# A change to a kernel

A Trainium2 kernel in Tile. Each change is traced through the code before it is run; then its result is given, and at the end why.

## The inputs

From the reference program:

~~~python
D_MODEL = 1024
BATCH = 1
SEQ = 256
DEPTH = 2
CTX_LEN = 256
GRID_W = 64
N_EVEN = (DEPTH + 1) // 2
N_ODD = DEPTH // 2
RMS_EPS = 1e-6
ADA_STD = 0.5 * D_MODEL ** -0.5
A_HEADS = 4
A_DK = 128
A_DV = 128
A_CHUNK = 64
A_WIDTH = A_HEADS * A_DV
B_GROUPS = 4
B_CH = 128
B_CHUNK = 128
B_WIDTH = B_GROUPS * B_CH
MIX_WIDTH = A_WIDTH + B_WIDTH
EVEN_IN = 3 * A_HEADS * A_DK + 2 * A_WIDTH + 2 * B_WIDTH
C_HEADS = 8
C_NOPE = 128
C_ROPE = 64
C_V = 128
C_QRANK = 384
C_KVRANK = 256
C_IN = C_QRANK + C_KVRANK + C_ROPE
Q_BLOCK = 128
ROPE_THETA = 10000.0
ATTN_SCALE = (C_NOPE + C_ROPE) ** -0.5
M_GROUPS = 4
M_PER_GROUP = 8
M_EXPERTS = M_GROUPS * M_PER_GROUP
M_TOPK = 2
M_FF = 512
M_ROWS = 256
kernel_name = 'hybrid_hgrn2_gmlp_mla_hmoe_dit'
_drawn_inputs = setup_inputs
def setup_inputs(seed: int = 0) -> dict:
    key = jax.random.key(seed)
    ks = iter(jax.random.split(key, 32))
    nrm = lambda shape, s: jax.random.normal(next(ks), shape, jnp.float32) * s
    gain = lambda shape: 1.0 + nrm(shape, 0.01)
    D = D_MODEL
    return {
        'x': nrm((BATCH, SEQ, D), 1.0),
        'c': nrm((BATCH, D), 1.0),
        'ctx': nrm((BATCH, CTX_LEN, D), 1.0),
        'c_ctx': nrm((D,), 1.0),
        'ada_w': nrm((DEPTH, D, 6 * D), ADA_STD),
        'ada_b': nrm((DEPTH, 6 * D), 0.01),
        'norm_mix_g': gain((DEPTH, D)),
        'norm_ffn_g': gain((DEPTH, D)),
        'ev_w_in': nrm((N_EVEN, D, EVEN_IN), D ** -0.5),
        'ev_lb_logits': nrm((N_EVEN + 1, A_HEADS * A_DK), 0.1),
        'ev_onorm_g': gain((N_EVEN, A_DV)),
        'ev_sgu_g': gain((N_EVEN, B_WIDTH)),
        'ev_w_s': nrm((N_EVEN, B_GROUPS, B_CHUNK, B_CHUNK), B_CHUNK ** -0.5),
        'ev_b_s': 1.0 + nrm((N_EVEN, B_GROUPS, B_CHUNK), 0.01),
        'ev_w_out': nrm((N_EVEN, MIX_WIDTH, D), MIX_WIDTH ** -0.5),
        'od_w_in': nrm((N_ODD, D, C_IN), D ** -0.5),
        'od_q_norm_g': gain((N_ODD, C_QRANK)),
        'od_w_uq': nrm((N_ODD, C_QRANK, C_HEADS * (C_NOPE + C_ROPE)), C_QRANK ** -0.5),
        'od_kv_norm_g': gain((N_ODD, C_KVRANK)),
        'od_w_ukv': nrm((N_ODD, C_KVRANK, C_HEADS * (C_NOPE + C_V)), C_KVRANK ** -0.5),
        'od_w_out': nrm((N_ODD, C_HEADS * C_V, D), (C_HEADS * C_V) ** -0.5),
        'moe_w_r1': nrm((DEPTH, D, M_GROUPS), D ** -0.5),
        'moe_b_r1': nrm((DEPTH, M_GROUPS), 0.01),
        'moe_w_r2': nrm((DEPTH, M_GROUPS, D, M_PER_GROUP), D ** -0.5),
        'moe_b_r2': nrm((DEPTH, M_GROUPS, M_PER_GROUP), 0.01),
        'moe_w_gu': nrm((DEPTH, M_EXPERTS, D, 2 * M_FF), D ** -0.5),
        'moe_w_dn': nrm((DEPTH, M_EXPERTS, M_FF, D), M_FF ** -0.5),
        'final_g': gain((D,)),
    }
def setup_inputs(seed=0):
    import zlib
    import numpy as np
    out = dict(_drawn_inputs(seed))
    spreads = {}
    factors = {'ctx': 2.858,
     'ada_b': 3.233,
     'norm_mix_g': 6.736,
     'norm_ffn_g': 5.628,
     'ev_lb_logits': 3.142,
     'ev_onorm_g': 8.0,
     'ev_sgu_g': 8.0,
     'ev_b_s': 8.0,
     'od_q_norm_g': 22.312,
     'od_kv_norm_g': 37.821,
     'moe_b_r1': 7.78,
     'moe_b_r2': 8.0,
     'final_g': 38.539}
    for name, (base, spread) in spreads.items():
        noise = np.random.default_rng([zlib.crc32(name.encode()), seed]).standard_normal(out[name].shape)
        drawn = base * np.exp(spread * noise) if base else spread * noise
        out[name] = __import__('jax').numpy.asarray(drawn.astype(out[name].dtype))
    for name, factor in factors.items():
        out[name] = (out[name] * factor).astype(out[name].dtype)
    return out
~~~

## The kernel

This version passes the check below. Parts that the changes do not touch are left out, as marked.

~~~python
from contextlib import ExitStack
import concourse.bass as bass
import concourse.tile as tile
from concourse import mybir
F32 = mybir.dt.float32
BF = mybir.dt.bfloat16
F32R = mybir.dt.float32r
I32 = mybir.dt.int32
AF = mybir.ActivationFunctionType
OP = mybir.AluOpType
AX = mybir.AxisListType
PSUM = bass.MemoryType.PSUM
DRAM = bass.MemoryType.DRAM
D = 1024
EPS = 1e-6
KC = 8
NE = 32
CAP = 64
GC = 2.0 * 0.7978845608028654 * 0.044715
def body(ctx, tc, I, out, dbg=None, stop=None):
    nc = tc.nc
    dbg = dbg or {}
    def open_wxa(l, n):
        wst = ExitStack()
        return wst, [wst.enter_context(tc.tile_pool(name=f"wxa{l}", bufs=n, side="right", reuse_waits="tile"))] * n
    consts = ctx.enter_context(tc.tile_pool(name="consts", bufs=1))
    wpa = ctx.enter_context(tc.tile_pool(name="wpa", bufs=2))
    wpb = ctx.enter_context(tc.tile_pool(name="wpb", bufs=2))
    dram = ctx.enter_context(tc.tile_pool(name="dram", bufs=1, space=DRAM))
    sm = ctx.enter_context(tc.tile_pool(name="sm", bufs=2))
    mm = nc.tensor.matmul
    tp = nc.tensor.transpose
    act = nc.scalar.activation
    V = nc.vector
    def dump(name, t):
        if name in dbg:
            nc.gpsimd.dma_start(dbg[name], t)
    nc.scalar.preload_act_table_set("natural_log_exp_and_others")
    crow = sm.tile([40, 128], F32, name="crow", bufs=1)
    for i, (src, n) in enumerate(((I["c"][0], 8), (I["c_ctx"], 8), (I["norm_mix_g"][0], 8), (I["ada_b"][0, 0:2 * D], 16))):
        nc.sync.dma_start(crow[8 * i:8 * i + n, :], src.rearrange("(k p) -> k p", p=128))
    xc = consts.tile([128, 4, D], F32, name="xc")
    for t in range(4):
        src = I["x"][0] if t < 2 else I["ctx"][0]
        nc.sync.dma_start(xc[:, t, :], src[(t % 2) * 128:(t % 2 + 1) * 128, :])
    jp = consts.tile([128, 128], F32, name="jp")
    nc.gpsimd.iota(jp, pattern=[[1, 128]], base=0, channel_multiplier=-1, allow_small_or_imprecise_dtypes=True)
    iota64 = consts.tile([128, CAP], F32, name="iota64")
    nc.gpsimd.iota(iota64, pattern=[[1, CAP]], base=0, channel_multiplier=0, allow_small_or_imprecise_dtypes=True)
    ident = consts.tile([128, 128], F32, name="ident")
    V.tensor_scalar(ident, jp, 0.0, None, op0=OP.is_equal)
    before = consts.tile([128, 128], BF, name="before")
    V.tensor_scalar(before, jp, 0.0, None, op0=OP.is_gt)
    ones = consts.tile([128, 128], BF, name="ones")
    V.memset(ones, 1.0)
    class Ps:
        def __init__(self, st, name, nacc, nbt, nad=0):
            self.pool = st.enter_context(tc.tile_pool(name=name, bufs=1, space=PSUM, reuse_waits="tile"))
            self.n = {"mm": nacc, "bt": nbt, "ad": nad}
        def __call__(self, tag, shape=(128, 512)):
            return self.pool.tile(list(shape), F32, name=tag, bufs=self.n[tag])
    def sigmoid_of(e, bound=True):
        if bound:
            V.tensor_scalar(e, e, 1.0e19, None, op0=OP.min)
        act(e, e, AF.Ln, bias=1.0)
        act(e, e, AF.Exp, scale=-1.0)
    def rsqrt(ss, n, inv):
        v = sm.tile([128, 8], F32, name="rs_v", bufs=4)[:, :n]
        y = sm.tile([128, 8], F32, name="rs_y", bufs=6)[:, :n]
        a = sm.tile([128, 8], F32, name="rs_a", bufs=4)[:, :n]
        V.tensor_scalar(v, ss, inv, EPS, op0=OP.mult, op1=OP.add)
        act(y, v, AF.Ln)
        act(y, y, AF.Exp, scale=-0.5)
        V.tensor_tensor(a, y, y, op=OP.mult)
        V.tensor_tensor(a, a, v, op=OP.mult)
        V.tensor_scalar(a, a, -0.5, 1.5, op0=OP.mult, op1=OP.add)
        V.tensor_tensor(y, y, a, op=OP.mult)
        return y
    def rstd_of(t, width, inv):
        ss = sm.tile([128, 1], F32, name="ss", bufs=4)
        junk = sm.tile([128, D], BF, name="junk", bufs=1)[:, :width]
        act(junk, t, AF.Square, accum_out=ss)
        return rsqrt(ss, 1, inv)
    def split(src, H, L):
        act(H, src, AF.Copy)
        V.tensor_tensor(L, src, H, op=OP.subtract)
    def mm3(out, lh, ll, rh, rl, start, stop):
        mm(out, lh, rh, start=start, stop=False, skip_group_check=True)
        mm(out, lh, rl, start=False, stop=False, skip_group_check=True)
        mm(out, ll, rh, start=False, stop=stop, skip_group_check=True)
    def bcast_row(pool, src, n, name, **kw):
        t = pool.tile([128, n], F32, name=name, **kw)
        nc.gpsimd.dma_start(t, bass.AP(tensor=src.tensor, offset=src.offset, ap=[[0, 128], [1, n]]))
        return t
    class Router:
        def __init__(self, l, NT, rs, cp, Q):
            self.l, self.NT, self.cp, self.Q = l, NT, cp, Q
            self.hs = [None] * NT
            wr = self.wr = cp.tile([128, KC, 36], F32, name="wr")
# ... lines 100 to 102 left out
            br = self.br = cp.tile([128, 36], F32, name="br")
# ... lines 104 to 108 left out
            self.io8 = cp.tile([128, 8], F32, name="io8")
            iota(self.io8, [[1, 8]], 0, 0)
            self.thr = cp.tile([128, 8], F32, name="thr")
            iota(self.thr, [[128, 8]], CAP, 0)
            self.cm = rs.tile([128, NT, 32], F32, name="cm")
            self.wsel = rs.tile([128, NT, 32], F32, name="wsel")
            self.nb = rs.tile([128, 32], F32, name="nb")
            self.nx = rs.tile([128, 1], I32, name="nx")
            self.lg = cp.tile([128, NT, 36], F32, name="lg")
        def tile(self, t, hs, A, S):
            cp, Q = self.cp, self.Q
            h2 = cp.tile([128, D], F32, name="h2", bufs=2)
            V.scalar_tensor_tensor(h2, xc[:, t, :], rstd_of(xc[:, t, :], D, 1.0 / D), A, op0=OP.mult, op1=OP.mult)
            V.tensor_tensor(h2, h2, S, op=OP.add)
            if t == 0:
                dump(f"h2_{self.l}", h2)
            h2T = cp.tile([128, KC, 128], F32, name="h2T", bufs=2)
            hv = h2.rearrange("t (p k) -> t k p", k=KC)
            for kk in range(2):
                p = Q("bt", (128, 4, 128))
                for k in range(4):
                    tp(p[:, k, :], hv[:, kk * 4 + k, :], ident)
                act(h2T[:, kk * 4:kk * 4 + 4, :], p, AF.Copy)
            pl = Q("bt")
            for k in range(KC):
                mm(pl[:, 0:36], h2T[:, k, :], self.wr[:, k, :], start=k == 0, stop=k == KC - 1)
            V.tensor_tensor(self.lg[:, t, :], pl[:, 0:36], self.br, op=OP.add)
            self.hs[t] = hs
            split(h2, hs[:, 0, :], hs[:, 1, :])
        def finish(self):
            NT, cp, Q, lg, l = self.NT, self.cp, self.Q, self.lg, self.l
            def small(shape, name, dt=F32):
                return cp.tile([128, NT] + shape, dt, name=name)
            def first_hot(x, m, n, name):
                q = small([n], name)
                V.tensor_tensor(q, x, m[:, :, None].to_broadcast([128, NT, n]), op=OP.is_equal)
                V.scalar_tensor_tensor(q, q, -16.0, self.io8[:, None, 0:n].to_broadcast([128, NT, n]),
                                       op0=OP.mult, op1=OP.add)
                mn = small([], name + "m")
                V.tensor_reduce(mn, q, axis=AX.X, op=OP.min)
                V.tensor_tensor(q, q, mn[:, :, None].to_broadcast([128, NT, n]), op=OP.is_equal)
                return q
            dump(f"lg{l}", lg)
# ... lines 152 to 156 left out
            V.tensor_tensor(pr, lg[:, :, 4:36].rearrange("p t (g e) -> p t g e", g=4),
                            gh[:, :, :, None].to_broadcast([128, NT, 4, 8]), op=OP.mult)
            l2 = small([8], "l2")
            V.tensor_reduce(l2, pr.rearrange("p t g e -> p t e g"), axis=AX.X, op=OP.add)
# ... lines 161 to 169 left out
            M = small([4, 8], "M")
            for t in range(NT):
                V.tensor_tensor(E2[:, t], gh[:, t, :, None].to_broadcast([128, 4, 8]),
                                h2h[:, t, None, :].to_broadcast([128, 4, 8]), op=OP.mult)
                V.tensor_tensor(M[:, t], gh[:, t, :, None].to_broadcast([128, 4, 8]),
                                h1[:, t, None, :].to_broadcast([128, 4, 8]), op=OP.mult)
            M = M.rearrange("p t g e -> p t (g e)")
            E2 = E2.rearrange("p t g e -> p t (g e)")
# ... lines 178 to 181 left out
            V.tensor_copy(Mb, M)
            prk = Q("bt", (128, 5, 32))
            for t in range(NT):
                mm(prk[:, t, :], before, Mb[:, t, :], start=t == 0, stop=t == 0, skip_group_check=True)
                for u in range(t):
                    mm(prk[:, t, :], ones, Mb[:, u, :], start=False, stop=u == t - 1, skip_group_check=True)
            for u in range(NT):
                mm(prk[:, 4, :], ones, Mb[:, u, :], start=False, stop=u == NT - 1, skip_group_check=True)
            cm = self.cm
            V.scalar_tensor_tensor(cm, prk[:, 0:NT, :], 1.0, M, op0=OP.add, op1=OP.mult)
            V.tensor_scalar(cm, cm, -1.0, None, op0=OP.add)
            dump(f"cm{l}", cm)
            nbm = cp.tile([128, 32, 8], F32, name="nbm")
            V.tensor_copy(nbm, prk[:, 4, :, None].to_broadcast([128, 32, 8]))
            V.tensor_tensor(nbm, nbm, self.thr[:, None, :].to_broadcast([128, 32, 8]), op=OP.is_gt)
            V.tensor_reduce(self.nb, nbm, axis=AX.X, op=OP.add)
            nxf = cp.tile([128, 1], F32, name="nxf")
            V.tensor_reduce(nxf, self.nb, axis=AX.X, op=OP.add)
            V.tensor_copy(self.nx, nxf)
            ge = small([4], "gex")
            V.tensor_tensor(ge, l1, gm[:, :, None].to_broadcast([128, NT, 4]), op=OP.subtract)
            act(ge, ge, AF.Exp)
            gs = small([], "gs")
# ... lines 205 to 214 left out
            V.tensor_tensor(m2, gs, m2, op=OP.mult)
            V.tensor_tensor(E1, E1, gs[:, :, None].to_broadcast([128, NT, 32]), op=OP.mult)
            V.tensor_tensor(E2, E2, m2[:, :, None].to_broadcast([128, NT, 32]), op=OP.mult)
            V.tensor_tensor(self.wsel, E1, E2, op=OP.add)
    def load(src, pool):
        r = []
        for i in range(2):
            w = pool.tile([128, 4, src.shape[1]], F32, name="w")
            nc.sync.dma_start(w, src[i * 512:(i + 1) * 512, :].rearrange("(k p) n -> p k n", p=128))
            r.append(w)
        return r
    mod = dram.tile([2, 6, 2, D], F32, name="mod")
    def even_layer(HL, main):
        pst = ExitStack()
        P = Ps(pst, "ps0", 4, 3, 1)
        W_in, W_out = I["ev_w_in"][0], I["ev_w_out"][0]
        with ExitStack() as st:
            ep = st.enter_context(tc.tile_pool(name="early", bufs=1))
            mp = st.enter_context(tc.tile_pool(name="mix0", bufs=1))
            cst = ep.tile([128, KC, 32], F32, name="cst")
            V.memset(cst, 0.0)
            pc = P("bt")
            tp(pc[:, 0:40], crow, ident[0:40, 0:40])
            ce = ep.tile([128, 40], F32, name="ce")
            act(ce[:, 0:16], pc[:, 0:16], AF.Exp, scale=-1.0)
# ... lines 240 to 242 left out
            V.tensor_copy(ce[:, 16:40], pc[:, 16:40])
            gmix, bcol = ce[:, 16:24], ce[:, 24:40]
            sbi = ep.tile([24, 24, 2], F32, name="sbi")
            nc.gpsimd.iota(sbi, pattern=[[1, 24], [0, 2]], base=0, channel_multiplier=-1,
                           allow_small_or_imprecise_dtypes=True)
            V.tensor_scalar(sbi, sbi, 0.0, None, op0=OP.is_equal)
            blk = ep.tile([128, 128], F32, name="blk")
# ... lines 250 to 253 left out
            for nm, op in (("inc0", OP.is_ge), ("inc1", OP.is_le), ("sfx0", OP.is_lt), ("sfx1", OP.is_gt)):
                tri[nm] = ep.tile([128, 128], F32, name=nm)
                V.scalar_tensor_tensor(tri[nm], jp, 0.0, blk, op0=op, op1=OP.mult)
            adab = ep.tile([24, 512], F32, name="adab")
            nc.gpsimd.dma_start(adab, I["ada_b"].rearrange("l (c n) -> (l c) n", n=512))
            gain = ep.tile([128, 3, 2, 128], F32, name="gain")
            V.memset(gain, 0.0)
            gains = {(1, 1): 0, (0, 4): 1, (1, 4): 2}
            for (l, g), i in gains.items():
                src = I["norm_mix_g" if g == 1 else "norm_ffn_g"][l]
                for j in range(4):
                    nc.gpsimd.dma_start(gain[32 * j:32 * j + 2, i], bass.AP(tensor=src.tensor, offset=src.offset + j * 128,
                                                                            ap=[[0, 2], [512, 2], [1, 128]]))
            def ada_load(l, c, pool):
                return load(I["ada_w"][l][:, c * 512:(c + 1) * 512], pool)
            def ada_chunk(l, c, w, cols=None):
                g, half = divmod(c, 2)
                pa = P("ad")
                for k in range(KC):
                    for j in range(4):
                        mm(pa[32 * j:32 * j + 32, 0:128], cst[:, k, :], w[k // 4][:, k % 4, j * 128:(j + 1) * 128],
                           start=k == 0, stop=cols is not None and k == KC - 1, skip_group_check=True)
                r = ep.tile([128, 128], F32, name="ada_r", bufs=2)
                if cols is not None:
                    act(r, pa[:, 0:128], AF.Copy)
                    tp(cols[:, c, :], r, ident)
                    return
                for j in range(4):
                    mm(pa[32 * j:32 * j + 2, 0:128], sbi[:, l * 12 + c, :], adab[:, j * 128:(j + 1) * 128],
                       start=False, stop=True, skip_group_check=True)
                if (l, g) in gains:
                    V.scalar_tensor_tensor(r, pa[:, 0:128], 1.0, gain[:, gains[l, g], half], op0=OP.add, op1=OP.mult)
                else:
                    act(r, pa[:, 0:128], AF.Copy)
                for j in range(4):
                    nc.gpsimd.dma_start(mod[l, g, :, half * 512 + j * 128:half * 512 + (j + 1) * 128],
                                        r[32 * j:32 * j + 2, :])
            hH = [HL.tile([128, KC, 256], F32R, name=f"hH{c}") for c in range(2)]
            hL = [HL.tile([128, KC, 256], F32R, name=f"hL{c}") for c in range(2)]
            rst = ExitStack()
            rp = rst.enter_context(tc.tile_pool(name="raw", bufs=5, side="right", reuse_waits="tile"))
            first = [ada_load(0, c, rp if c < 2 else (wpb, rp)[c == 3]) for c in range(4)]
            ahead = [load(W_in[:, 2048:2560], wpa)]
            raws = [mp.tile([128, 4, 512], F32, name=n) for n in ("sg", "catO")]
            raw = [raws[k // 4][:, k % 4, :] for k in range(KC)]
            dg = rp.tile([128, 4, 128], F32, name="diag", bufs=1)
            for t in range(4):
                V.tensor_scalar(dg[:, t, :], ident, rstd_of(xc[:, t, :], D, 1.0 / D), None, op0=OP.mult)
            for k in range(KC):
# ... lines 303 to 306 left out
                if k % 2:
                    act(raw[k], p, AF.Copy)
                else:
                    V.tensor_copy(raw[k], p)
            pcol = P("mm", (128, 4, 128))
            for c in range(4):
                ada_chunk(0, c, first[c], pcol)
            cols = ep.tile([128, 2, 2, 4, 2], F32, name="cols")
            pv_ = pcol.rearrange("p (g h) (b x) -> p g h b x", g=2, x=32)
            for g in range(2):
                for hf in range(2):
                    V.tensor_tensor(cols[:, g, hf], pv_[:, g, hf, :, 0:2],
                                    bcol[:, g * 8 + hf * 4:g * 8 + hf * 4 + 4, None].to_broadcast([128, 4, 2]), op=OP.add)
            cols = cols.rearrange("p g h b c -> p g (h b) c")
            V.scalar_tensor_tensor(cols[:, 1], cols[:, 1], 1.0, gmix[:, :, None].to_broadcast([128, KC, 2]),
                                   op0=OP.add, op1=OP.mult)
            def modulated(k):
                for c in range(2):
                    cs_ = slice(256 * c, 256 * c + 256)
                    V.tensor_scalar(raw[k][:, cs_], raw[k][:, cs_], cols[:, 1, k, c:c + 1], cols[:, 0, k, c:c + 1],
                                    op0=OP.mult, op1=OP.add)
                    split(raw[k][:, cs_], hH[c][:, k, :], hL[c][:, k, :])
            def tok(a, k, t):
                return a[t // 2][:, k, (t % 2) * 128:(t % 2 + 1) * 128]
            def load_head(h, pool):
                r = []
                for i in range(2):
                    w = pool.tile([128, 4, 4, 128], F32, name="w")
                    for part in range(4):
                        nc.sync.dma_start(w[:, :, part, :],
                                          W_in[i * 512:(i + 1) * 512, part * 512 + h * 128:part * 512 + (h + 1) * 128]
                                          .rearrange("(k p) n -> p k n", p=128))
                    r.append(w)
                return r
            todo = [(0, c) for c in range(4, 12)] + [(1, c) for c in range(12)]
            adaq = []
            def ada_ahead():
                if todo:
                    l, c = todo.pop(0)
                    adaq.append((l, c, ada_load(l, c, wpb)))
            def between(k, nxt):
                if k in (0, 2, 4) and adaq:
                    ada_chunk(*adaq.pop(0))
                    ada_ahead()
                if k == 4 and nxt is not None:
                    ahead.append(nxt())
            def proj(aH, aL, nxt, pre=None):
                w = ahead.pop(0)
                acc = [P("mm") for _ in range(4)]
                for k in range(KC):
                    if pre is not None:
                        pre(k)
                    WH = mp.tile([128, 512], F32R, name="WH", bufs=4)
                    WL = mp.tile([128, 512], F32R, name="WL", bufs=4)
                    split(w[k // 4][:, k % 4, :], WH, WL)
                    for t in range(4):
                        mm3(acc[t], tok(aH, k, t), tok(aL, k, t), WH, WL, k == 0, k == KC - 1)
                    between(k, nxt)
                return acc
            def evac(t, dst, p):
                act(dst, p, AF.Copy) if t % 2 else V.tensor_copy(dst, p)
            ada_ahead()
            acc = proj(hH, hL, lambda: load_head(0, wpa), modulated)
            rst.close()
            gst = ExitStack()
            gp = gst.enter_context(tc.tile_pool(name="gla", bufs=1, side="right", reuse_waits="tile"))
            l0 = bcast_row(gp, I["ev_lb_logits"][0], 512, "qT", bufs=2)
            l1 = bcast_row(gp, I["ev_lb_logits"][1], 512, "qT", bufs=2)
            lb = mp.tile([128, 512], F32, name="lb")
            olb = mp.tile([128, 512], F32, name="olb")
            ong = bcast_row(mp, I["ev_onorm_g"][0], 128, "ong")
            sgug = bcast_row(mp, I["ev_sgu_g"][0], 512, "sgug")
            bsr = mp.tile([4, 128], F32, name="bsr")
            nc.gpsimd.dma_start(bsr, I["ev_b_s"][0])
            wsr = gp.tile([128, 4, 128], F32, name="o2")
            nc.gpsimd.dma_start(wsr, I["ev_w_s"][0].rearrange("g t s -> t g s"))
            sg = mp.tile([128, 4, 512], F32, name="sg")
            for t in range(4):
                evac(t, sg[:, t, :], acc[t])
            for t in range(4):
                e = mp.tile([128, 512], F32, name="ge", bufs=2)
# ... lines 388 to 390 left out
                sv_ = sg[:, t, :].rearrange("p (h c) -> p h c", h=4)
                nc.gpsimd.tensor_tensor(sv_, sv_, ong[:, None, :].to_broadcast([128, 4, 128]), op=OP.mult)
            pws = P("bt")
            for g in range(4):
                tp(pws[:, g * 128:(g + 1) * 128], wsr[:, g, :], ident)
            wsT = mp.tile([128, 4, 128], F32, name="wsT")
            V.tensor_copy(wsT.rearrange("p g t -> p (g t)"), pws)
            pbs = P("bt")
            tp(pbs[:, 0:4], bsr, ident[0:4, 0:4])
            bsc = mp.tile([128, 4], F32, name="bsc")
            V.tensor_copy(bsc, pbs[:, 0:4])
            lm = gp.tile([128, 512], F32, name="o2")
# ... lines 403 to 412 left out
            for d in range(2):
                am[d] = gp.tile([128, 4, 128], F32, name=f"am{d}")
                nc.gpsimd.memset(am[d], 0.0)
            H = {}
            def head_proj(h, nxt):
                w = ahead.pop(0)
                acc = [P("mm") for _ in range(4)]
                for k in range(KC):
                    WH = mp.tile([128, 512], F32R, name="WH", bufs=4)
                    WL = mp.tile([128, 512], F32R, name="WL", bufs=4)
                    split(w[k // 4][:, k % 4].rearrange("p a n -> p (a n)"), WH, WL)
                    for t in range(4):
                        mm3(acc[t], tok(hH, k, t), tok(hL, k, t), WH, WL, k == 0, k == KC - 1)
                    between(k, nxt)
                q = gp.tile([128, 4, 128], F32, name="q")
                f = gp.tile([128, 4, 2, 128], F32, name="f", bufs=2)
                v = gp.tile([128, 4, 128], F32, name="v", bufs=2)
                for t in range(4):
                    act(f[:, t].rearrange("p a n -> p (a n)"), acc[t][:, 128:384], AF.Exp, scale=-1.0)
                    V.tensor_copy(q[:, t, :], acc[t][:, 0:128])
                    V.tensor_copy(v[:, t, :], acc[t][:, 384:512])
                pq = P("bt")
                for t in range(4):
                    tp(pq[:, t * 128:(t + 1) * 128], q[:, t, :], ident)
                qT = gp.tile([128, 512], F32, name="qT", bufs=2)
                act(qT, pq, AF.Copy)
                H[h] = (qT, f, v)
            catO = mp.tile([128, 4, 512], F32, name="catO")
            def gla(h):
# ... lines 442 to 445 left out
                sigmoid_of(ff)
                V.tensor_tensor(f8, f8, olb[:, None, hs].to_broadcast([128, 8, 128]), op=OP.mult)
                V.tensor_tensor(f8, f8, lb[:, None, hs].to_broadcast([128, 8, 128]), op=OP.add)
                lf = gp.tile([128, 4, 2, 128], F32, name="lf")
                act(lf.rearrange("p t d n -> p (t d n)"), ff, AF.Ln)
# ... lines 451 to 453 left out
                for d in range(2):
                    pb = P("bt")
                    for t in range(4):
                        mm(pb[:, t * 128:(t + 1) * 128], lf[:, t, d, :], tri[f"inc{d}"], start=True, stop=True)
                    eb = gp.tile([128, 512], F32, name=f"eb{d}")
                    act(eb, pb, AF.Exp)
                    kd[d] = gp.tile([128, 512], F32, name=f"kd{d}")
                    act(kd[d], pb, AF.Exp, scale=-1.0)
                    dec[d] = gp.tile([128, 8], F32, name=f"dec{d}")
                    off = 63 if d == 0 else 0
                    V.tensor_copy(dec[d], eb[:, off:512:64])
                    qd[d] = eb
                    V.tensor_tensor(eb, qT, eb, op=OP.mult)
                    pk = P("bt")
                    for t in range(4):
                        tp(pk[:, t * 128:(t + 1) * 128], kk[:, t, d, :], ident)
                    V.tensor_tensor(kd[d], kd[d], pk, op=OP.mult)
                    px = P("bt", (128, 4, 128))
                    mm(px, tri[f"sfx{d}"], lf[:, :, d, :], start=True, stop=True)
                    kt[d] = gp.tile([128, 4, 128], F32, name=f"kt{d}")
                    act(kt[d], px, AF.Exp)
                    nc.gpsimd.tensor_tensor(kt[d], kt[d], kk[:, :, d, :], op=OP.mult)
                for d in range(2):
                    psc = P("bt", (128, 4, 128))
                    for t in range(4):
                        mm(psc[:, t, :], kd[d][:, t * 128:(t + 1) * 128], qd[d][:, t * 128:(t + 1) * 128],
                           start=True, stop=True)
                    V.copy_predicated(am[d], tri[f"inc{d}"].bitcast(I32)[:, None, :].to_broadcast([128, 4, 128]), psc)
                order = {0: [(2, 0), (2, 1), (3, 0), (3, 1), (0, 0), (0, 1), (1, 0), (1, 1)],
                         1: [(3, 1), (3, 0), (2, 1), (2, 0), (1, 1), (1, 0), (0, 1), (0, 0)]}
                for d in range(2):
                    S[d] = gp.tile([128, 7, 128], F32, name=f"S{d}")
                    pd = [P("bt", (128, 4, 128)) for _ in range(2)]
                    for i in range(7):
                        t, hf = order[d][i]
                        sl = slice(64 * hf, 64 * hf + 64)
                        mm(pd[hf][:, i // 2, :], kt[d][sl, t, :], v[sl, t, :], start=True, stop=True)
                    for i in range(7):
                        t, hf = order[d][i]
                        if i == 0:
                            V.tensor_copy(S[d][:, 0, :], pd[hf][:, 0, :])
                        else:
                            V.scalar_tensor_tensor(S[d][:, i, :], S[d][:, i - 1, :], dec[d][:, t * 2 + hf:t * 2 + hf + 1],
                                                   pd[hf][:, i // 2, :], op0=OP.mult, op1=OP.add)
                po = P("bt", (128, 4, 128))
                for t in range(4):
                    mm(po[:, t, :], am[0][:, t, :], v[:, t, :], start=t == 0, stop=False, skip_group_check=True)
                    mm(po[:, t, :], am[1][:, t, :], v[:, t, :], start=False, stop=False, skip_group_check=True)
                for i in range(1, 8):
                    for d in range(2):
                        t, hf = order[d][i]
                        mm(po[64 * hf:64 * hf + 64, t, :], qd[d][:, t * 128 + 64 * hf:t * 128 + 64 * hf + 64],
                           S[d][:, i - 1, :], start=False, stop=i == 7, skip_group_check=True)
                o2 = gp.tile([128, 4, 128], F32, name="o2")
                act(o2, po, AF.Square)
                ss = sm.tile([128, 8], F32, name="ssh", bufs=2)
                V.tensor_reduce(ss[:, 0:4], o2, axis=AX.X, op=OP.add)
                rstd = rsqrt(ss[:, 0:4], 4, 1.0 / 128)
                V.tensor_tensor(o2, po, rstd[:, :, None].to_broadcast([128, 4, 128]), op=OP.mult)
                V.tensor_tensor(o2, o2, sg[:, :, hs], op=OP.mult)
                pt = P("bt")
                for t in range(4):
                    tp(pt[:, t * 128:(t + 1) * 128], o2[:, t, :], ident)
                act(catO[:, h, :], pt, AF.Copy)
            def gelu(dst, z):
                a = mp.tile([128, 512], F32, name="ge", bufs=2)
                act(a, z, AF.Square)
                V.scalar_tensor_tensor(a, a, 1.0 / 0.044715, z, op0=OP.add, op1=OP.mult)
                V.tensor_scalar(a, a, -43.0 / GC, None, op0=OP.max)
                act(a, a, AF.Exp, scale=-GC)
                sigmoid_of(a, bound=False)
                V.tensor_tensor(dst, a, z, op=OP.mult)
            cH, cL = [], []
            def cat_split(k):
                for c in range(2):
                    if k < 4:
                        split(catO[:, k, 256 * c:256 * c + 256], cH[c][:, k, :], cL[c][:, k, :])
                    else:
                        s_ = sv[:, 2 * c:2 * c + 2, (k - 4) * 128:(k - 3) * 128]
                        d_ = [a[c][:, k, :].rearrange("p (t n) -> p t n", t=2) for a in (cH, cL)]
                        split(s_, *d_)
            head_proj(0, lambda: load_head(1, wpa))
            for h in range(1, 4):
                gla(h - 1)
                head_proj(h, (lambda: load(W_in[:, 3072:3584], wpa)) if h == 3 else (lambda: load_head(h + 1, wpa)))
            gla(3)
            acc = proj(hH, hL, lambda: load(W_in[:, 2560:3072], wpa))
            sv = mp.tile([128, 4, 512], F32, name="sv")
            for t in range(4):
                evac(t, sv[:, t, :], acc[t])
            for t in range(4):
                gv = mp.tile([128, 512], F32, name="gv", bufs=2)
                gelu(gv, sv[:, t, :])
                bst = sm.tile([128, 6], F32, name="bst")
                V.bn_stats(bst, gv)
                mv = sm.tile([128, 2], F32, name="mv")
# ... lines 550 to 552 left out
                V.tensor_tensor(gv, gv, sgug, op=OP.mult)
                pv = P("bt", (128, 4, 128))
                for g in range(4):
                    mm(pv[:, g, :], wsT[:, g, :], gv[:, g * 128:(g + 1) * 128], start=True, stop=True)
                V.tensor_tensor(sv[:, t].rearrange("p (g c) -> p g c", g=4), pv,
                                bsc[:, :, None].to_broadcast([128, 4, 128]), op=OP.add)
            acc = proj(hH, hL, lambda: load(W_out[:, 0:512], wpa))
            zu = mp.tile([128, 4, 512], F32, name="sg")
            for t in range(4):
                evac(t, zu[:, t, :], acc[t])
            ahead.append(load(W_out[:, 512:1024], wpb))
            cH += [HL.tile([128, KC, 256], F32R, name=f"hH{c}") for c in range(2)]
            cL += [HL.tile([128, KC, 256], F32R, name=f"hL{c}") for c in range(2)]
            for t in range(4):
                gu = mp.tile([128, 512], F32, name="gv", bufs=2)
                gelu(gu, zu[:, t, :])
                V.tensor_tensor(gu, gu, sv[:, t, :], op=OP.mult)
                pt = P("bt", (128, 4, 128))
                for g in range(4):
                    tp(pt[:, g, :], gu[:, g * 128:(g + 1) * 128], ident)
                evac(t, sv[:, t].rearrange("p (g c) -> p g c", g=4), pt)
            w = ahead.pop(0)
            acc0 = [P("mm") for _ in range(4)]
            for k in range(KC):
                cat_split(k)
                WH = mp.tile([128, 512], F32R, name="WH", bufs=4)
                WL = mp.tile([128, 512], F32R, name="WL", bufs=4)
# ... lines 580 to 583 left out
        rs = main.enter_context(tc.tile_pool(name="rs0", bufs=1, reuse_waits="tile"))
        wst, wxa = open_wxa(0, 6)
        with ExitStack() as st:
            cp = st.enter_context(tc.tile_pool(name="out0", bufs=1, reuse_waits="tile"))
            R = Router(0, 4, rs, cp, P)
            def residual(t, half, p):
                hs = slice(half * 512, (half + 1) * 512)
                if t % 2 == 0:
                    g_ = mod[0, 2, t // 2]
                    gates[half] = cp.tile([128, 512], F32, name="gate", bufs=2)
                    nc.gpsimd.dma_start(gates[half], bass.AP(tensor=g_.tensor, offset=g_.offset + half * 512,
                                                             ap=[[0, 128], [1, 512]]))
                y = cp.tile([128, 512], F32, name="ymix", bufs=2)
                V.tensor_tensor(y, p, gates[half], op=OP.mult)
                (V if half else nc.gpsimd).tensor_tensor(xc[:, t, hs], xc[:, t, hs], y, op=OP.add)
            gates = {}
            for t in range(4):
                residual(t, 0, acc0[t])
            rows, w = {}, ahead[0]
            for c in range(2):
                rows[c] = (bcast_row(cp, mod[0, 4, c], D, "rA"), bcast_row(cp, mod[0, 3, c], D, "rS"))
                tiles = (2 * c, 2 * c + 1)
                acc = {t: P("mm") for t in tiles}
                for k in range(KC):
                    WH = cp.tile([128, 512], F32R, name="WH", bufs=3)
                    WL = cp.tile([128, 512], F32R, name="WL", bufs=3)
# ... lines 610 to 612 left out
                for t in tiles:
                    residual(t, 1, acc[t])
                    R.tile(t, HL.tile([128, 2, D], F32R, name=("hH0", "hL0", "hH1", "hL1")[t]), *rows[c])
# ... lines 616 to 618 left out
    def moe(R, wxa, nwb, ahead=None):
        l, NT, cm, wsel, nb, nx, hs = R.l, R.NT, R.cm, R.wsel, R.nb, R.nx, R.hs
        with ExitStack() as st:
            mo = st.enter_context(tc.tile_pool(name=f"moe{l}", bufs=1, reuse_waits="tile"))
            Q = Ps(st, f"psm{l}", 4, 2, 2)
            gate = [bcast_row(mo, mod[l, 5, c], D, f"gt{c}") for c in range(NT // 2)]
            bst_ = ExitStack()
            wxb = bst_.enter_context(tc.tile_pool(name=f"wxb{l}", bufs=nwb, reuse_waits="tile"))
            slots = [wpa] * 2 + [wpb] * 2 + wxa + [wxb] * nwb
            cnt = [0]
            def wtile():
                pool = slots[cnt[0] % len(slots)]
                cnt[0] += 1
                return pool.tile([128, 2, D], F32, name="w")
            def load(src, n):
                r = []
                for i in range(n):
                    w = wtile()
                    nc.sync.dma_start(w, src[i * 256:(i + 1) * 256, :].rearrange("(k p) n -> p k n", p=128))
                    r.append(w)
                return r
            def gather(places, weights, io):
                a = places.shape[2]
                P = mo.tile([128, NT, 128], F32R, name="P", bufs=2)
# ... lines 643 to 645 left out
                G = [Q("mm") for _ in range(2)]
# ... lines 647 to 651 left out
                Pw = mo.tile([128, NT, 128], F32, name="Pw")
                V.tensor_tensor(Pw.rearrange("p t (a n) -> p t a n", a=a), Pv.bitcast(F32),
                                weights[:, :, :, None].to_broadcast([128, NT, a, 128 // a]), op=OP.mult)
                Gs = mo.tile([128, 8, 128], F32, name="Gs")
                for c in range(2):
                    act(Gs[:, 4 * c:4 * c + 4].rearrange("p j n -> p (j n)"), G[c], AF.Copy)
                xT = mo.tile([128, 8, 128], F32, name="xT", bufs=2)
# ... lines 659 to 666 left out
                ws = mo.tile([128, 1], F32, name="ws", bufs=2)
                junk = mo.tile([128, 512], BF, name="wsj")[:, 0:NT * 128]
                act(junk, pt[:, 0:NT, :].rearrange("p t n -> p (t n)"), AF.Copy, accum_out=ws)
                PT = mo.tile([128, NT, 128], F32R, name="PT", bufs=2)
                V.tensor_scalar(PT, pt[:, 0:NT, :], 0.0, None, op0=OP.is_gt)
                return xT, PT, ws
            def gate_up(xT, par, wg):
# ... lines 674 to 679 left out
                h = mo.tile([128, 256], F32, name="hh", bufs=2)
# ... lines 681 to 687 left out
                hT = mo.tile([128, 2, 2, CAP], F32, name="hT", bufs=4)
                act(hT.rearrange("p c j s -> p j c s"), ph[:, 0:256].rearrange("p (j c s) -> p j c s", j=2, c=2), AF.Copy)
                return hT
            def down(hT, wd, PT, ws):
# ... lines 692 to 697 left out
                y = [mo.tile([128, 2, 512], F32R, name=f"y{c}") for c in range(2)]
# ... lines 699 to 701 left out
                for t in range(NT):
                    for c in range(2):
# ... lines 704 to 707 left out
                        g = mo.tile([128, 512], F32, name="g", bufs=2)
                        V.tensor_tensor(g, cb, gate[t // 2][:, hs_], op=OP.mult)
                        V.tensor_tensor(xc[:, t, hs_], xc[:, t, hs_], g, op=OP.add)
            def overflow(ov, n):
                NB_ = 16
                inc = ov.tile([128, 32], F32, name="inc", bufs=2)
                V.tensor_copy(inc, nb)
                for sh in (1, 2, 4, 8, 16):
                    nxt = ov.tile([128, 32], F32, name="inc", bufs=2)
# ... lines 717 to 719 left out
                sta = ov.tile([128, 32], F32, name="sta")
                V.tensor_tensor(sta, inc, nb, op=OP.subtract)
                ib = ov.tile([128, NB_, 32], F32, name="ib")
                nc.gpsimd.iota(ib, pattern=[[1, NB_], [0, 32]], base=0, channel_multiplier=0,
                               allow_small_or_imprecise_dtypes=True)
                ie = ov.tile([128, NB_, 32], F32, name="ie")
                nc.gpsimd.iota(ie, pattern=[[0, NB_], [1, 32]], base=0, channel_multiplier=0,
                               allow_small_or_imprecise_dtypes=True)
                io = ov.tile([128, 128], F32, name="io")
                nc.gpsimd.iota(io, pattern=[[1, 128]], base=0, channel_multiplier=0,
                               allow_small_or_imprecise_dtypes=True)
                oh = ov.tile([128, NB_, 32], F32, name="oh")
                oh2 = ov.tile([128, NB_, 32], F32, name="oh2")
# ... lines 733 to 736 left out
                ebf = ov.tile([128, NB_], F32, name="ebf")
                V.tensor_reduce(ebf, ie, axis=AX.X, op=OP.add)
                ebi = ov.tile([128, NB_], I32, name="ebi")
# ... lines 740 to 743 left out
                r0 = ov.tile([128, NB_], F32, name="r0")
                V.tensor_reduce(r0, ib, axis=AX.X, op=OP.add)
                with tc.For_i(0, n, 1) as i:
                    eb = nc.values_load(ebi[0:1, bass.ds(i, 1)], engines=[mybir.EngineType.SP], min_val=0, max_val=NE - 1)
                    wg, wd = [], []
                    for j in range(6):
                        w = (wxa[0] if j < len(wxa) else wpb).tile([128, 2, D], F32, name="w")
# ... lines 751 to 754 left out
                    row = ov.tile([128, 33], F32, name="row")
                    V.tensor_copy(row[:, 0:32], oh[:, bass.ds(i, 1), :].rearrange("p a e -> p (a e)"))
                    V.tensor_copy(row[:, 32:33], r0[:, bass.ds(i, 1)])
                    tmp = ov.tile([128, NT, 32], F32, name="tmp")
                    cme = ov.tile([128, NT, 1], F32, name="cme")
                    we = ov.tile([128, NT, 1], F32, name="we")
# ... lines 761 to 766 left out
            def pair(p):
                return gather(cm[:, :, 2 * p:2 * p + 2], wsel[:, :, 2 * p:2 * p + 2], iota64)
# ... lines 769 to 782 left out
            with ExitStack() as ost:
                ov = ost.enter_context(tc.tile_pool(name=f"ov{l}", bufs=1, reuse_waits="tile"))
# ... lines 785 to 787 left out
    def odd_layer(HL, main):
        rs = main.enter_context(tc.tile_pool(name="rs1", bufs=1, reuse_waits="tile"))
        wst, wxa = open_wxa(1, 4)
        with ExitStack() as st:
            lp = st.enter_context(tc.tile_pool(name="mla", bufs=1, reuse_waits="tile"))
            Q = Ps(st, "psa", 4, 4)
            W_in = I["od_w_in"][0]
            cs = lp.tile([128, 2, 2, 32], F32, name="cs")
            nc.gpsimd.dma_start(cs, I["rope"].rearrange("(t p) a n -> p t a n", p=128))
            gr = lp.tile([5, 128], F32, name="gr")
# ... lines 798 to 801 left out
            gcol = lp.tile([128, 5], F32, name="gcol")
            V.tensor_copy(gcol, pg[:, 0:5])
            gate = bcast_row(lp, mod[1, 2, 0], D, "gate")
            rows = lp.tile([32, 128], F32, name="mrow")
# ... lines 806 to 808 left out
            cols = lp.tile([128, 2, 2, KC], F32, name="mcol")
            V.tensor_copy(cols.rearrange("p g c k -> p (g c k)"), pm[:, 0:32])
            hT = lp.tile([128, KC, 512], F32, name="hT")
            dg = lp.tile([128, 4, 128], F32, name="diag")
# ... lines 813 to 821 left out
            def normT(p, width, t, dst, g0):
                n = width // 128
                q = lp.tile([128, 384], F32, name="nrm", bufs=2)[:, 0:width]
                act(q, p, AF.Copy)
                rstd = rstd_of(p, width, 1.0 / width)
                dn = lp.tile([128, 128], F32, name="dn", bufs=2)
# ... lines 828 to 834 left out
            def rope(dst, src, t, nh):
                sv = src.rearrange("p h (a b n) -> p h a b n", a=2, b=2)
                dv = dst.rearrange("p h (a b n) -> p h a b n", a=2, b=2)
                for a in range(2):
                    c = cs[:, t, 0, None, a * 16:a * 16 + 16].to_broadcast([128, nh, 16])
                    s = cs[:, t, 1, None, a * 16:a * 16 + 16].to_broadcast([128, nh, 16])
                    tmp = lp.tile([128, 8, 16], F32, name="rtmp", bufs=2)[:, 0:nh]
# ... lines 842 to 844 left out
                    tmp = lp.tile([128, 8, 16], F32, name="rtmp", bufs=2)[:, 0:nh]
# ... lines 846 to 848 left out
            qnT = lp.tile([128, 3, 256], F32, name="qnT")
            kvT = lp.tile([128, 2, 512], F32, name="kvT")
            krT = lp.tile([128, 512], F32, name="krT")
# ... lines 852 to 858 left out
            for t in range(4):
# ... lines 860 to 862 left out
                kr = lp.tile([128, 2, 64], F32, name="kr", bufs=2)
# ... lines 864 to 873 left out
            ap = att.enter_context(tc.tile_pool(name="att", bufs=1, reuse_waits="tile"))
            qT = ap.tile([128, 8, 256], F32, name="qT")
            qr = ap.tile([128, 2, 8, 64], F32, name="qr")
            qrT = ap.tile([128, 4, 256], F32, name="qrT")
            for c in range(2):
                wq = []
                for i in range(2):
                    w = wpa.tile([128, 3, 2, 192], F32, name="w")
# ... lines 882 to 904 left out
            for hh in range(2):
                w = wpb.tile([128, 2, 4, 256], F32, name="w")
# ... lines 907 to 909 left out
            knT = ap.tile([128, 8, 512], F32, name="knT")
            vv = ap.tile([128, 4, D], F32, name="vv")
# ... lines 912 to 925 left out
            for h in range(8):
                hb = slice(64 * (h % 2), 64 * (h % 2) + 64)
                PT = ap.tile([128, 4, 256], F32, name="PT", bufs=2)
                for t in range(2):
# ... lines 930 to 933 left out
                    mx = sm.tile([128, 2], F32, name="amx", bufs=4)
                    V.tensor_reduce(mx[:, 0:1], p, axis=AX.X, op=OP.max)
                    V.tensor_scalar(mx[:, 1:2], mx[:, 0:1], -sc, None, op0=OP.mult)
                    P = ap.tile([128, 4, 128], F32, name="P", bufs=2)
                    sa = sm.tile([128, 1], F32, name="asum", bufs=4)
# ... lines 939 to 950 left out
            cp = st.enter_context(tc.tile_pool(name="out1", bufs=1, reuse_waits="tile"))
            R = Router(1, 2, rs, cp, Q)
            rA, rS = bcast_row(cp, mod[1, 4, 0], D, "rA"), bcast_row(cp, mod[1, 3, 0], D, "rS")
            for half in range(2):
                w = load(I["od_w_out"][0][:, half * 512:(half + 1) * 512], wpa)
                hs = slice(half * 512, (half + 1) * 512)
                for t in range(2):
# ... lines 958 to 960 left out
                    y = cp.tile([128, 512], F32, name="ymix", bufs=2)
                    V.tensor_tensor(y, p, gate[:, hs], op=OP.mult)
                    V.tensor_tensor(xc[:, t, hs], xc[:, t, hs], y, op=OP.add)
                    if half:
                        R.tile(t, HL.tile([128, 2, D], F32R, name=f"h2p{t}"), rA, rS)
            R.finish()
        return wst, wxa, R
    with ExitStack() as main:
        HL = main.enter_context(tc.tile_pool(name="hl", bufs=1))
# ... lines 970 to 977 left out
    with ExitStack() as main:
        HL = main.enter_context(tc.tile_pool(name="hl1", bufs=1, reuse_waits="tile"))
# ... lines 980 to 983 left out
    with tc.tile_pool(name="fin", bufs=2) as fp:
        fg = bcast_row(fp, I["final_g"], D, "fg")
        for t in range(2):
            o = fp.tile([128, D], F32, name="fo")
            V.scalar_tensor_tensor(o, xc[:, t, :], rstd_of(xc[:, t, :], D, 1.0 / D), fg, op0=OP.mult, op1=OP.mult)
            nc.sync.dma_start(out[0, t * 128:(t + 1) * 128, :], o)
_INS = ['x', 'c', 'ctx', 'c_ctx', 'ada_w', 'ada_b', 'norm_mix_g', 'norm_ffn_g', 'ev_w_in', 'ev_lb_logits',
# ... lines 991 to 993 left out
def rope_table():
    import numpy as np
    half, grid_w, seq = 32, 64, 256
    inv = np.float32(10000.0) ** (-np.arange(0, half, 2, dtype=np.float32) / np.float32(half))
    r = np.repeat(np.arange(seq // grid_w, dtype=np.float32), grid_w)
    col = np.tile(np.arange(grid_w, dtype=np.float32), seq // grid_w)
    ang = np.concatenate([r[:, None] * inv, col[:, None] * inv], axis=1).astype(np.float32)
    return np.stack([np.cos(ang), np.sin(ang)], axis=1).astype(np.float32)
def kernel(**inputs):
# ... lines 1003 to 1006 left out
    arrays, I = {}, {}
    for name in _INS + ["rope"]:
        a = rope_table() if name == "rope" else np.ascontiguousarray(inputs[name])
        arrays[f"in_{name}_dram"] = a
        I[name] = nc.dram_tensor(f"in_{name}_dram", a.shape, mybir.dt.from_np(a.dtype), kind="ExternalInput").ap()
    out = nc.dram_tensor("out_0_dram", (1, 256, 1024), F32, kind="ExternalOutput").ap()
# ... lines 1013 to 1018 left out
~~~

## The check

Each version is built for the chip and then run in the instruction-level simulator with its race detector on. The run must end, and the outputs must be finite and agree with the reference within bounds. A version can fail by a data race, a semaphore race, a deadlock, NaN or inf, wrong values, a read of memory that it has not written, or a refusal by the build. The simulator fills memory that was never written with NaN and refuses most reads of bytes that still belong to an earlier tile. Tile gives a tile its slot at its first write; tiles of one tag take their slots in the order in which the code first writes them, while other ready work may be reordered; a deadlock over slots is found when the kernel is built.

## Change 1, to the kernel above

~~~diff
--- before.py
+++ after.py
@@ -38,7 +38,7 @@
     nc.scalar.preload_act_table_set("natural_log_exp_and_others")
     crow = sm.tile([40, 128], F32, name="crow", bufs=1)
     for i, (src, n) in enumerate(((I["c"][0], 8), (I["c_ctx"], 8), (I["norm_mix_g"][0], 8), (I["ada_b"][0, 0:2 * D], 16))):
-        nc.sync.dma_start(crow[8 * i:8 * i + n, :], src.rearrange("(k p) -> k p", p=128))
+        nc.scalar.dma_start(crow[8 * i:8 * i + n, :], src.rearrange("(k p) -> k p", p=128))
     xc = consts.tile([128, 4, D], F32, name="xc")
     for t in range(4):
         src = I["x"][0] if t < 2 else I["ctx"][0]
@@ -218,7 +218,7 @@
             V.tensor_tensor(self.wsel, E1, E2, op=OP.add)
     def load(src, pool):
         r = []
-        for i in range(2):
+        for i in range(src.shape[0] // 512):
             w = pool.tile([128, 4, src.shape[1]], F32, name="w")
             nc.sync.dma_start(w, src[i * 512:(i + 1) * 512, :].rearrange("(k p) n -> p k n", p=128))
             r.append(w)
@@ -292,8 +292,12 @@
             hL = [HL.tile([128, KC, 256], F32R, name=f"hL{c}") for c in range(2)]
             rst = ExitStack()
             rp = rst.enter_context(tc.tile_pool(name="raw", bufs=5, side="right", reuse_waits="tile"))
-            first = [ada_load(0, c, rp if c < 2 else (wpb, rp)[c == 3]) for c in range(4)]
-            ahead = [load(W_in[:, 2048:2560], wpa)]
+            first, w0 = {}, []
+            for hf in range(2):
+                for g in range(2):
+                    first[2 * g + hf] = ada_load(0, 2 * g + hf, wpb if (hf, g) == (1, 0) else rp)
+                w0 += load(W_in[hf * 512:(hf + 1) * 512, 2048:2560], wpa)
+            ahead = [w0]
             raws = [mp.tile([128, 4, 512], F32, name=n) for n in ("sg", "catO")]
             raw = [raws[k // 4][:, k % 4, :] for k in range(KC)]
             dg = rp.tile([128, 4, 128], F32, name="diag", bufs=1)
@@ -308,22 +312,22 @@
                     act(raw[k], p, AF.Copy)
                 else:
                     V.tensor_copy(raw[k], p)
-            pcol = P("mm", (128, 4, 128))
-            for c in range(4):
-                ada_chunk(0, c, first[c], pcol)
-            cols = ep.tile([128, 2, 2, 4, 2], F32, name="cols")
-            pv_ = pcol.rearrange("p (g h) (b x) -> p g h b x", g=2, x=32)
-            for g in range(2):
-                for hf in range(2):
-                    V.tensor_tensor(cols[:, g, hf], pv_[:, g, hf, :, 0:2],
+            pcol = P("bt", (128, 4, 128))
+            cols = [ep.tile([128, 2, 4, 2], F32, name=f"cols{hf}") for hf in range(2)]
+            def first_cols(hf):
+                for g in range(2):
+                    ada_chunk(0, 2 * g + hf, first[2 * g + hf], pcol)
+                    V.tensor_tensor(cols[hf][:, g], pcol[:, 2 * g + hf].rearrange("p (b x) -> p b x", x=32)[:, :, 0:2],
                                     bcol[:, g * 8 + hf * 4:g * 8 + hf * 4 + 4, None].to_broadcast([128, 4, 2]), op=OP.add)
-            cols = cols.rearrange("p g h b c -> p g (h b) c")
-            V.scalar_tensor_tensor(cols[:, 1], cols[:, 1], 1.0, gmix[:, :, None].to_broadcast([128, KC, 2]),
-                                   op0=OP.add, op1=OP.mult)
+                V.scalar_tensor_tensor(cols[hf][:, 1], cols[hf][:, 1], 1.0,
+                                       gmix[:, 4 * hf:4 * hf + 4, None].to_broadcast([128, 4, 2]), op0=OP.add, op1=OP.mult)
             def modulated(k):
+                if k % 4 == 0:
+                    first_cols(k // 4)
+                co = cols[k // 4][:, :, k % 4]
                 for c in range(2):
                     cs_ = slice(256 * c, 256 * c + 256)
-                    V.tensor_scalar(raw[k][:, cs_], raw[k][:, cs_], cols[:, 1, k, c:c + 1], cols[:, 0, k, c:c + 1],
+                    V.tensor_scalar(raw[k][:, cs_], raw[k][:, cs_], co[:, 1, c:c + 1], co[:, 0, c:c + 1],
                                     op0=OP.mult, op1=OP.add)
                     split(raw[k][:, cs_], hH[c][:, k, :], hL[c][:, k, :])
             def tok(a, k, t):
~~~

### Trace

1. The hunks, in order.
- Hunk 1: the four `crow` loads move from `nc.sync` to `nc.scalar`; same slices of `crow` [40,128].
- Hunk 2: `load` runs `src.shape[0] // 512` trips instead of 2; tag "w" in the given pool.
- Hunk 3: the first loads are reordered: chunks 0, 2, W_in rows 0:512, chunks 1, 3, W_in rows 512:1024. Pools `rp` (bufs=5), `wpb`, `wpa` (bufs=2).
- Hunk 4: `pcol` moves from tag "mm" (4 slots) to "bt" (3 slots); `cols` becomes `cols0`, `cols1`; the `ada_chunk` calls move into `first_cols(hf)`, called from `modulated(k)` at k=0 and k=4, inside `proj`.

2. Hunk 1. Is a plain fp32 copy legal from the scalar queue? The Trainium skill, "DMA: Bandwidth & Descriptors", states that a DMA issued from ACT is HWDGE like one from SP and serves plain copies. No cast is involved. Rows 0:8, 8:16, 16:24, 24:40 are all written before `tp(pc[:, 0:40], crow, ...)`, a dependency Tile tracks on the tile. The neighbour on the engine is `preload_act_table_set`, which touches no `crow` bytes. Closed.

3. Hunk 2. `ada_w[l][:, ...]`, `W_in[:, ...]`, `W_out[:, ...]` and `od_w_out[0][:, ...]` have 1024 rows: 1024 // 512 = 2 trips as before. The new source `W_in[hf*512:(hf+1)*512, 2048:2560]` has 512 rows: one trip, slice `src[0:512, :]`. The `load` inside `moe` is a separate function. `w0` ends as two tiles [128,4,512], and `w[k // 4][:, k % 4, :]` finds row block k in them for k=0..7.

4. Hunk 3, slot counts. (hf,g)=(0,0): chunk 0, `rp`, w tiles 1 and 2. (0,1): chunk 2, `rp`, tiles 3 and 4. Then `w0[0]`, `wpa` slot 1. (1,0): chunk 1, `wpb`, both slots. (1,1): chunk 3, `rp`, tile 5 takes the last of 5 slots and tile 6 needs a release. Then `w0[1]`, `wpa` slot 2. Old code: chunks 0, 1, 3 in `rp`, also six tiles, so the space is the same. `dg` has its own tag "diag".

5. Can tile 6 get a slot? The first `rp` tile, `first[0][0]`, is read only by `mm(pa[...], cst[:, k, :], w[k // 4][...])` for k=0..3 in `ada_chunk(0, 0, ...)`. That chunk needs `cst`, its own weights and the "ad" slot. It is the first user of "ad" and runs at `modulated(0)`. It needs nothing loaded after tile 6 on the sync queue. Tile 6 then gets the slot, and `w0[1]` follows; its first reader is `split` at k=4. No cycle.

6. `wpb`. Chunk 1 holds both slots until `first_cols(1)` at k=4. `ada_ahead()` before `proj` loads chunk (0,4) into `wpb`, so its DMA needs chunk 1's release. Its consumer: `between(k, nxt)` has `if k in (0, 2, 4) and adaq: ada_chunk(*adaq.pop(0))`. At k=0 `adaq` holds (0,4), so `ada_chunk(0, 4, w)` is written right after the k=0 matmuls, before `first_cols(1)`. In the old code all four first chunks were consumed before `proj`; that removed block gave this order.

7. The "ad" tag. `Ps(pst, "ps0", 4, 3, 1)` gives `nad=1`: one slot. `pa = P("ad")` in program order: chunk 0, chunk 2 (k=0, `first_cols(0)`), chunk 4 (`between(0)`), chunk 5 (`between(2)`), chunk 1, chunk 3 (k=4, `first_cols(1)`), chunk 6 (`between(4)`). Tiles of one tag are first written in the order the code writes them. So `pa` of chunk 1 is first written after `pa` of chunks 4 and 5, and with one slot only after their release.

8. Does that order close a cycle?
- `pa` of chunk 4 is first written by `mm(pa[0:32, 0:128], cst[:, 0, :], w[0][:, 0, 0:128], start=True ...)`, which reads the first w tile of chunk 4.
- That tile is written by `nc.sync.dma_start(w, ...)` in `load(..., wpb)`; it is the third "w" tile of `wpb`, bufs=2, and needs `first[1][0]` or `first[1][1]` released.
- Those tiles are read by the matmuls of `ada_chunk(0, 1, first[1], pcol)`, every one of which writes `pa` of chunk 1; release depends on all accessors.
- `pa` of chunk 1 comes after `pa` of chunk 4 in its tag's order.
Could chunk 4's load take the slots first instead? Within tag "w" of `wpb`, chunk 1's DMAs are written first, so they hold both slots. Does a line make `adaq` empty at k=0? The diff leaves `ada_ahead()` standing directly before `acc = proj(hH, hL, lambda: load_head(0, wpa), modulated)`, and `todo` starts with (0,4). Neither order can be changed by reordering ready work: chunk 4's `pa` waits on chunk 4's weights, those on chunk 1's matmuls, those on chunk 4's `pa`. The cycle holds on every schedule.

9. `pcol` in "bt". Shape (128,4,128) fp32 is 2048 bytes a partition, one bank. It lives from chunk 0's `tp(cols[:, c, :], r, ident)` to k=4, one of 3 slots; `proj`'s four `acc` fill the 4 "mm" slots, which `pcol` no longer shares. The `p` of the raw loop is allocated in lines left out; its readers are printed and precede. The Trainium skill, "PSUM — Partial Sum Buffer", says a `first_mm` clears bits and not data, so columns 0 and 2 survive later transposes into the bank, and they are already read by then. Tile orders TensorE writes and VectorE reads on one tile. No fault here.

10. Indices. Chunk c = 2g+hf lands in `pcol[:, 2g+hf]`, written just before its read. The view `p (b x)`, x=32, `[:, :, 0:2]` is [128,4,2], equal to old `pv_[:, g, hf, :, 0:2]`. Bias columns g*8+hf*4: 0, 8, 4, 12, within `bcol`'s 16. `gmix[:, 4*hf:4*hf+4]` matches k = 4hf+b. `co = cols[k // 4][:, :, k % 4]` is [128,2,2]: k=0 reads `cols0` b=0, k=4 `cols1` b=0, k=7 `cols1` b=3. `co[:, 1, c:c+1]` and `co[:, 0, c:c+1]` are fp32 [128,1] scalars in SBUF, both written in `first_cols`. One PSUM input per VectorE op. The values would match the old ones.

11. `rst.close()` still follows `proj`, so the `rp` tiles of chunk 3 are read at k=4 inside the pool's life. `r` ("ada_r", bufs=2) is consumed within each chunk and adds no cycle of its own.

12. Weighing. Hunks 1 and 2, the `rp` count and the index arithmetic close. The one fault is the slot cycle of step 8 between the two `wpb` slots and the single "ad" slot; it rests on printed lines and on the first-write order within a tag, and is certain on every schedule. A deadlock over slots is found when the kernel is built, so nothing later is reached. The forecast is a deadlock reported at build.

Verdict before the run: it deadlocks (chance of passing: 4 in 100).

### Result

The version deadlocked.

~~~text
DeadlockException: Deadlock detected!
Tile w_282 (needed by I-283, InstDMACopy from kernel.py::223) is waiting for a slot of tag 'w' (without tag= or offset=, a tile's tag is its name) of pool 'wpb' (bufs=2); all of that tag's slots are held by w_162, w_164.
Tile w_1069 (needed by I-1070, InstDMACopy from kernel.py::340) is waiting for a slot of tag 'w' (without tag= or offset=, a tile's tag is its name) of pool 'wpa' (bufs=2); all of that tag's slots are held by w_691, w_696.
Tile WH_848 (needed by I-850, InstActivation from kernel.py::85) is waiting for a slot of tag 'WH' (without tag= or offset=, a tile's tag is its name) of pool 'mix0' (bufs=4); all of that tag's slots are held by WH_628, WH_707, WH_729, WH_751.
If the tiles on a line above must be live at the same time, raise bufs= for their tag or give some of them another tag.
  line 1017, in kernel: with tile.TileContext(nc, schedule_with_timeline_sim=True) as tc:
~~~

## Trying a fix

Step 8's cycle: w_282 is chunk 4's first `wpb` tile; w_162 and w_164 are chunk 1's. WH_848 and w_1069 queue behind the stalled k=4 work. A repair must load chunk 4 only after `first_cols(1)` and replace the two lost chances in `between`.

~~~diff
--- before.py
+++ after.py
@@ -325,4 +325,6 @@
                 if k % 4 == 0:
                     first_cols(k // 4)
+                if k == 4:
+                    ada_ahead()
                 co = cols[k // 4][:, :, k % 4]
                 for c in range(2):
@@ -350,5 +352,5 @@
                     adaq.append((l, c, ada_load(l, c, wpb)))
             def between(k, nxt):
-                if k in (0, 2, 4) and adaq:
+                if k in (0, 2, 4, 6) and adaq:
                     ada_chunk(*adaq.pop(0))
                     ada_ahead()
@@ -370,5 +372,4 @@
             def evac(t, dst, p):
                 act(dst, p, AF.Copy) if t % 2 else V.tensor_copy(dst, p)
-            ada_ahead()
             acc = proj(hH, hL, lambda: load_head(0, wpa), modulated)
             rst.close()
~~~

`adaq` stays empty at k=0 and k=2, so the "ad" order becomes chunks 0, 2, 1, 3, 4 and chunk 4's weights need only earlier matmuls. Without k=6, nineteen chances would serve twenty queued chunks; with it the queue empties before `W_out` enters `wpb`. New risk: the k=6 load may queue behind `load_head`'s second tile, which needs only the k=7 split. `pcol` and SBUF totals are unchanged; a hidden second fault remains possible but unlikely. Chance of passing: 87 in 100.

The patched version passed the check.

The patched version passed, which confirms the cycle; it was not run on a chip. It cures the fault and keeps all of change 1, giving up ada work at k=0 and k=2 of the first `proj`. The demand before the patch, "must load chunk 4 only after `first_cols(1)`", is too strong: by the slot rule, writing its `ada_chunk` later suffices. So is "replace the two lost chances": with nineteen left for twenty chunks, one more suffices.

## Why change 1 failed

The rule, from the check's statement: tiles of one tag are first written in the order in which the code writes them. `Ps(pst, "ps0", 4, 3, 1)` gives "ad" one slot, so a later `pa` waits for the release of every earlier one. In the passing kernel `for c in range(4)` ran `ada_chunk(0, c, first[c], pcol)` before `proj`, so chunk 1's weights were consumed before `between` could write chunk 4's.

On a chip. The build stops while the instructions are being ordered, so no program exists and nothing reaches a chip.

The trace in hindsight. Step 8 decided it, on the order set out in steps 6 and 7; the message confirms the `wpb` wait, though it prints no "ad" line. Its other two lines fit a stall that spreads from there. Recounted, these hold: six "w" tiles against five `rp` slots, and bias offsets 0, 8, 4, 12. The "ad" order 0, 2, 4, 5, 1, 3, 6 holds for the failing version; in the patched version it is 0, 2, 1, 3, 4, 5. That version keeps every hunk of the change, so its pass agrees with steps 2 to 5 and 9 to 11.

To carry over. When a change moves the last reader of a prefetched tile later in the code, check every load that waits for that tile's slot. If its consumer is now written before the moved reader, and the moved reader needs a slot of another tag that the consumer must first release, the slots form a cycle. A tag of one slot that both write makes this certain; a tag of more slots can do it too, since its tiles are still first written in the order in which the code writes them.
